# A change to a kernel

A Trainium2 kernel in raw Bass. Each change is traced through the code before it is run; then its result is given, and at the end why.

## The inputs

From the reference program:

~~~python
D_MODEL = 1024
BATCH = 1
SEQ = 512
DEPTH = 1
HEAD_DIM = 64
SWA_Q_HEADS = 8
SWA_KV_HEADS = 2
SWA_WINDOW = 128
FOX_HEADS = 8
BLOCK = 128
ROPE_THETA = 10000.0
N_EXPERTS = 32
TOP_K = 4
D_FF_EXPERT = D_MODEL
SWIGLU_LIMIT = 7.0
SWIGLU_ALPHA = 1.702
EPS = 1e-6
NEG = -1e30
ATTN_SCALE = HEAD_DIM ** -0.5
SWA_Q_W = SWA_Q_HEADS * HEAD_DIM
SWA_KV_W = SWA_KV_HEADS * HEAD_DIM
FOX_W = FOX_HEADS * HEAD_DIM
IN_SPLITS = (SWA_Q_W, SWA_KV_W, SWA_KV_W, FOX_W, FOX_W, FOX_W, FOX_HEADS, 2 * D_MODEL)
IN_W = SWA_Q_W + 2 * SWA_KV_W + 3 * FOX_W + FOX_HEADS + 2 * D_MODEL
kernel_name = "hybrid_swa_sink_fox_moe_block"
_drawn_inputs = setup_inputs
def setup_inputs(seed: int = 0) -> dict:
    key = jax.random.key(seed)
    ks = jax.random.split(key, 24)
    f32 = jnp.float32
    def nrm(k, shape, scale):
        return jax.random.normal(k, shape, f32) * scale
    L = DEPTH
    return {
        "x": nrm(ks[0], (BATCH, SEQ, D_MODEL), 1.0),
        "positions": (jnp.arange(SEQ, dtype=jnp.int32)[None, :]
                      + jax.random.randint(ks[1], (BATCH, 1), 0, 4096, dtype=jnp.int32)),
        "norm1_g": 1.0 + nrm(ks[2], (L, D_MODEL), 0.02),
        "w_in": nrm(ks[3], (L, D_MODEL, IN_W), D_MODEL ** -0.5),
        "b_forget": 3.0 + nrm(ks[4], (L, FOX_HEADS), 0.5),
        "b_gate": nrm(ks[5], (L, 2 * D_MODEL), 0.02),
        "q_norm_swa": 1.0 + nrm(ks[6], (L, HEAD_DIM), 0.02),
        "k_norm_swa": 1.0 + nrm(ks[7], (L, HEAD_DIM), 0.02),
        "sinks": nrm(ks[8], (L, SWA_Q_HEADS), 0.5),
        "q_norm_fox": 1.0 + nrm(ks[9], (L, HEAD_DIM), 0.02),
        "k_norm_fox": 1.0 + nrm(ks[10], (L, HEAD_DIM), 0.02),
        "w_o_swa": nrm(ks[11], (L, SWA_Q_W, D_MODEL), SWA_Q_W ** -0.5),
        "w_o_fox": nrm(ks[12], (L, FOX_W, D_MODEL), FOX_W ** -0.5),
        "w_out": nrm(ks[13], (L, D_MODEL, D_MODEL), D_MODEL ** -0.5),
        "norm2_g": 1.0 + nrm(ks[14], (L, D_MODEL), 0.02),
        "w_router": nrm(ks[15], (L, D_MODEL, N_EXPERTS), D_MODEL ** -0.5),
        "b_router": nrm(ks[16], (L, N_EXPERTS), 0.01),
        "w_gate_up": nrm(ks[17], (L, N_EXPERTS, D_MODEL, 2 * D_FF_EXPERT), D_MODEL ** -0.5),
        "b_gate_up": nrm(ks[18], (L, N_EXPERTS, 2 * D_FF_EXPERT), 0.01),
        "w_down": nrm(ks[19], (L, N_EXPERTS, D_FF_EXPERT, D_MODEL), D_FF_EXPERT ** -0.5),
        "b_down": nrm(ks[20], (L, N_EXPERTS, D_MODEL), 0.01),
    }
def setup_inputs(seed=0):
    import zlib
    import numpy as np
    out = dict(_drawn_inputs(seed))
    spreads = {}
    factors = {'b_gate': 4.408,
     'q_norm_swa': 3.457,
     'k_norm_swa': 3.969,
     'sinks': 31.057,
     'k_norm_fox': 3.563,
     'b_gate_up': 8.0,
     'b_down': 8.0}
    for name, (base, spread) in spreads.items():
        noise = np.random.default_rng([zlib.crc32(name.encode()), seed]).standard_normal(out[name].shape)
        drawn = base * np.exp(spread * noise) if base else spread * noise
        out[name] = __import__('jax').numpy.asarray(drawn.astype(out[name].dtype))
    for name, factor in factors.items():
        out[name] = (out[name] * factor).astype(out[name].dtype)
    return out
~~~

## The kernel

This version passes the check below. Parts that the changes do not touch are left out, as marked.

~~~python
from contextlib import ExitStack
import numpy as np
import concourse.bass as bass
from concourse import mybir
F32 = mybir.dt.float32
F32R = mybir.dt.float32r
BF16 = mybir.dt.bfloat16
I32 = mybir.dt.int32
ALU = mybir.AluOpType
ACT = mybir.ActivationFunctionType
AX = mybir.AxisListType
P = 128
HD = 64
ROPE_THETA = 10000.0
TOP_K = 4
LIMIT = 7.0
ALPHA = 1.702
EPS = 1e-6
NEG = -1e30
SCALE = HD ** -0.5
GW = 256
GROUP = 32
N_GROUPS = 3
SLOTS = GROUP * N_GROUPS
MAGIC = 12582912.0
TWO_PI = 2.0 * np.pi
# ... lines 27 to 29 left out
def bc(ap, axis, n):
    new = ap.unsqueeze(axis)
    shape = list(new.shape)
    shape[axis] = n
    return new.broadcast_to(shape)
def hybrid_block(nc, x, positions, norm1_g, w_in, b_forget, b_gate, q_norm_swa, k_norm_swa, sinks,
                 q_norm_fox, k_norm_fox, w_o_swa, w_o_fox, w_out, norm2_g, w_router, b_router,
                 w_gate_up, b_gate_up, w_down, b_down, out):
    T, D = x.shape[1:]
    NB, KD = T // P, D // P
    HF = b_forget.shape[1]
    HQ = sinks.shape[1]
    QW, FW = HQ * HD, HF * HD
    KV = (w_in.shape[2] - QW - 3 * FW - HF - 2 * D) // (2 * HD)
    KVW = KV * HD
    QKV = QW + 2 * KVW + 3 * FW
    E, F = w_gate_up.shape[1], w_down.shape[2]
    F2 = 2 * F
    assert (NB, KD, HQ, HF, KV, E, F, QKV) == (4, 8, 8, 8, 2, 32, 1024, 2304)
    KA, VA, QF = QW, QW + KVW, QW + 2 * KVW
    KF, VF = QF + FW, QF + 2 * FW
    FL, GATE = QKV, QKV + HF
    SWA_H, FOX_H = HQ + KV, 2 * HF
    N_QKV, N_GATE, N_O, N_OUT = QKV // GW, 2 * D // GW, D // GW, D // GW
    N_WIDE = N_QKV // 2
    QKV_OUT = N_WIDE + N_QKV % 2
    KH = KD // 2
    G_GATE, G_O = N_QKV, N_QKV + N_GATE
    G_OUT = G_O + N_O
    G_END = G_OUT + N_OUT
    SMALL, N_SMALL = 2 * GROUP, E // 2
    MAX_EXTRA = T * TOP_K // SMALL - 1
    LEVELS = -(-T // SMALL) - 1
    ITEMS = 2 * E + 2
    PAIRS = E // 2 - 1
    MAX_PAIRS = PAIRS + -(-MAX_EXTRA // 2)
# ... lines 66 to 70 left out
    with ExitStack() as ctx:
# ... lines 72 to 75 left out
            def __init__(self, size):
                self.start, self.end = Region.top, Region.top + size
                self.at = self.start
                Region.top = self.end
                assert self.end <= nc.sbuf_usable_end, (self.end, nc.sbuf_usable_end)
            def rewind(self, offset=0):
                self.at = self.start + offset
            def put(self, name, shape, dt=F32):
                size = int(np.prod(shape[1:])) * (2 if dt == BF16 else 4)
                t = nc.alloc_sbuf_tensor_at(name, shape, dt, offset=self.at)
                Region.offset[name] = self.at
                self.at += (size + 31) // 32 * 32
                assert self.at <= self.end, (name, self.at - self.end)
                return t
        def in_place_of(old, name, shape, dt=F32):
            return nc.alloc_sbuf_tensor_at(name, shape, dt, offset=Region.offset[old])
        K = 1024
# ... lines 93 to 121 left out
        x_tok = xreg.put("x_tok", [P, NB, D])
# ... lines 123 to 140 left out
        xg = r2.put("xg", [SLOTS, D])
        xT = r2.put("xT", [P, KD, SLOTS])
# ... lines 143 to 164 left out
        HN = SWA_H + FOX_H
        ident = const.put("ident", [P, P])
# ... lines 167 to 190 left out
        g2_near = const.put("g2_near", [P, KD])
# ... lines 192 to 226 left out
        put_even, put_even_b = in_place_of("upto", "put_even", [P, T], F32R), in_place_of("c_rows", "put_even_b", [P, T], F32R)
        put_odd = in_place_of("w_rt", "put_odd", [P, T], F32R)
# ... lines 229 to 275 left out
        gu_tok = r1.put("gu_tok", [P, N_GROUPS, F // 2])
        act_g = r1.put("act_g", [P, KD, SLOTS])
        act_u = r1.put("act_u", [P, KD, SLOTS])
        act_s = r1.put("act_s", [P, KD, SLOTS])
        gate_all = r1.put("gate_all", [P, ITEMS, 2])
        ps = ctx.enter_context(nc.psum_tensor("ps", [P, 8, 512], F32))
        xT_a = ps[:, 6, 0:5 * SLOTS].rearrange("p (k s) -> p k s", k=5)
        xT_b = ps[:, 7, 0:3 * SLOTS].rearrange("p (k s) -> p k s", k=3)
        list_v = ps[:, 3, 0:10].rearrange("p (a n) -> p a n", a=2)
        cnt_col, order_row, big_ps = ps[0:E, 4, 64:65], ps[0:1, 0, 0:E], ps[:, 0, E:2 * E]
        extra_ps = ps[:, 3, 128:128 + 3 * E].rearrange("p (a x) -> p a x", a=3)
        h2_dram = nc.dram_tensor("h2_dram", (T, D), F32, kind="Internal").ap()
        x_v = x[0].rearrange("(c p) d -> p c d", p=P)
        w_in_v = w_in[0].rearrange("(k p) n -> p k n", p=P)
        w_oa_v = w_o_swa[0].rearrange("(k p) n -> p k n", p=P)
# ... lines 291 to 294 left out
        def sem(name):
            return ctx.enter_context(nc.semaphore(name))
# ... lines 297 to 323 left out
        h2_ready, h2_stored = sem("h2_ready"), sem("h2_stored")
# ... lines 325 to 334 left out
        row_sum, gates_step = sem("row_sum"), sem("gates_step")
        sel_ready, list_ps, idx_ready, xg_in = sem("sel_ready"), sem("list_ps"), sem("idx_ready"), sem("xg_in")
        xT_ps, xT_ready = sem("xT_ps"), sem("xT_ready")
        gu_used = [sem(f"gu_used{q}") for q in range(KD // 2)]
        bank_done, rows_kept, gu_turned, gu_out = sem("bank_done"), sem("rows_kept"), sem("gu_turned"), sem("gu_out")
        g_ready, u_ready, sig_ready, gs_ready = sem("g_ready"), sem("u_ready"), sem("sig_ready"), sem("gs_ready")
        a_ready = sem("a_ready")
        dn_used = [sem(f"dn_used{j}") for j in (0, 1)]
        y_high, y_kept, put_ready = sem("y_high"), sem("y_kept"), sem("put_ready")
        sums_ps, sums_added, out_done = sem("sums_ps"), sem("sums_added"), sem("out_done")
        row_copied, turn = sem("row_copied"), sem("turn")
        x_raw, token_ready = sem("x_raw"), sem("token_ready")
        def groups(i):
            return N_GROUPS - i % 2
        def groups_before(i):
            return 3 * i - i // 2
        def lists_before(i):
            return 2 * i - i // 2
        def counted(per_pair, at, pair):
            return at if pair is None else pair * per_pair + at
        def gu_chunk(k):
            return gu_head[:, k, :] if k < 6 else gu_tail[:, k - 6, :]
        def dn_chunk(i, j):
            return (dn_odd0, dn_odd1)[j][:, :] if i % 2 else dn_even[:, j, :]
        def every_second(t):
            return slice(t // 2 * 2 * P + t % 2, (t // 2 + 1) * 2 * P, 2)
        def every_fourth(t):
            return slice(t // 4 * 4 * P + t % 4, (t // 4 + 1) * 4 * P, 4)
        units = [(c, b, h) for c in reversed(range(NB)) for b in (0, 1) for h in range(8)]
        NU = len(units)
        NP = NU // 2
        QKT = [(s, j) for s in range(4) for j in range((HQ // 2, KV, HF // 2, HF // 2)[s])]
        QKT_BANK = (4, 5, 2, 3)
        def turned(s, j):
            bank = ps[:, QKT_BANK[QKT.index((s, j)) % 4], :]
            return (qaT, kaT, qfT, kfT)[s][:, j, :], bank, (1.0, 1.0, g_fx[:, 0:1], g_fx[:, 1:2])[s]
        def width(n):
            c, fox, _ = units[n]
            return (c + 1) * P if fox else min(c + 1, 2) * P
        block = ctx.enter_context(nc.Block())
        @block.sync
        def _(sp):
            for c in range(NB):
                sp.dma_start(x_tok[:, c, :], x_v[:, c, :]).then_inc(x_in[c], 16)
            for g in range(G_END):
                if g >= 2:
# ... lines 381 to 385 left out
                elif g < G_O:
                    c0 = g * GW if g < G_GATE else GATE + (g - G_GATE) * GW
                    sp.dma_start(dst, w_in_v[:, :, c0:c0 + GW]).then_inc(s, 16)
                elif g < G_OUT:
                    c0 = (g - G_O) * GW
                    sp.dma_start(dst[:, 0:4], w_oa_v[:, :, c0:c0 + GW]).then_inc(s, 16)
                    sp.dma_start(dst[:, 4:8], w_ob_v[:, :, c0:c0 + GW]).then_inc(s, 16)
                else:
                    c0 = (g - G_OUT) * GW
                    sp.dma_start(dst, w_out_v[:, :, c0:c0 + GW]).then_inc(s, 16)
                if g == 0:
                    sp.dma_start(wfl[:, :, 0:HF], w_in_v[:, :, FL:FL + HF]).then_inc(wfl_in, 16)
# ... lines 398 to 412 left out
            def load_gu(e, q):
                src = w_gu_v[e, q] if isinstance(e, int) else w_gu_v[bass.ds(e, 1), q].rearrange("a p n -> (a p) n")
                two = gu_head[:, 2 * q:2 * q + 2, :] if q < 3 else gu_tail[:, :, :]
                sp.dma_start(two.rearrange("p a n -> p (a n)"), src).then_inc(gu_in[q], 16)
            def load_dn(e, i, j):
                src = w_dn_v[e, j] if isinstance(e, int) else w_dn_v[bass.ds(e, 1), j].rearrange("a p n -> (a p) n")
                sp.dma_start(dn_chunk(i, j), src).then_inc(dn_in[i % 2][j], 16)
# ... lines 420 to 434 left out
            e1 = sp.value_load(experts[0:1, 1:2], min_val=0, max_val=E - 1)
            sp.wait_ge(xg_in, 16)
            for j in (0, 1):
                load_dn(e1, 1, j)
            def gu_free(q, i, pair=None):
                if q < KD // 2 - 1:
                    sp.wait_ge(gu_used[q], counted(2, i, pair))
                else:
                    sp.wait_ge(bank_done, counted(5, groups_before(i), pair))
# ... lines 444 to 464 left out
            def then(ins):
                steps[0] += 1
                ins.then_inc(pool_step, 1)
                pool.wait_ge(pool_step, steps[0])
# ... lines 469 to 527 left out
            def gather(i):
                n = 2 * GROUP if i % 2 else SLOTS
                g.indirect_dma_start(out=xg[0:n, :], out_offset=None, in_=h2_dram[:, :],
                                     in_offset=bass.IndirectOffsetOnAxis(ap=idx_g[0:n, 0:1], axis=0)).then_inc(xg_in, 16)
            def put(table, n):
                g.tensor_scalar(table[:, :], token_of[:, :], put_row[:, n:n + 1], None, ALU.is_equal).then_inc(put_ready, 1)
# ... lines 534 to 584 left out
            def split_high(g):
                act.wait_ge(stage_in[g % 2], stage_waits[g])
                if g >= 2:
                    act.wait_ge(group_done, g - 1)
                sc.copy(st_h[:, g % 2], st_w[:, g % 2]).then_inc(split_hi, 1)
# ... lines 590 to 646 left out
            def keep_even_turned(m):
                act.wait_ge(pT_ps, m + 1)
                if m >= 2:
                    act.wait_ge(pv_done, m - 1)
                sc.copy(pT_sb[:, 0, 0:width(m)], ps[:, 4, 0:width(m)]).then_inc(pT_even, 1)
# ... lines 652 to 674 left out
            def keep_odd(k):
                act.wait_ge(h2T_ps, k + 1)
                sc.activation(h2T[:, k, :], ps[:, 5, :], ACT.Identity,
                              scale=vcol[:, 8 + k:9 + k]).then_inc(h2T_out[1], 1)
# ... lines 679 to 697 left out
            def keep_rows(i, pair=None):
                if i > 0:
                    act.wait_ge(gu_turned, counted(5, groups_before(i), pair))
                for n in range(groups(i)):
                    act.wait_ge(bank_done, counted(5, groups_before(i) + n + 1, pair))
                    sc.copy(gu_tok[:, n, :], ps[:, n, :]).then_inc(rows_kept, 1)
            def sigmoid(i, pair=None):
                s = slice(0, groups(i) * GROUP)
                act.wait_ge(g_ready, counted(2, i + 1, pair))
                if i > 0:
                    act.wait_ge(gs_ready, counted(2, i, pair))
                sc.activation(act_s[:, :, s], act_g[:, :, s], ACT.Sigmoid, scale=ALPHA).then_inc(sig_ready, 1)
            def weigh(i, pair=None):
                col = slice(i, i + 1) if pair is None else bass.ds(pair * 2 + i, 1)
                act.wait_ge(dn_used[1], counted(2, i + 1, pair))
                for a in (0,) if i % 2 else (0, 1):
                    ins = sc.activation(y_hi[i % 2 * 2 + a][:, :], ps[:, 4 + a, :], ACT.Identity,
                                        scale=gate_all[:, col, a:a + 1].rearrange("p a n -> p (a n)"))
                ins.then_inc(y_high, 1)
# ... lines 717 to 731 left out
        def _(dve):
            v = nc.vector
            steps = [0]
            def then(ins):
                steps[0] += 1
                ins.then_inc(dve_step, 1)
                dve.wait_ge(dve_step, steps[0])
            def split_low(g):
                dve.wait_ge(split_hi, g + 1)
                v.tensor_tensor(st_l[:, g % 2], st_w[:, g % 2], st_h[:, g % 2].bitcast(F32),
                                ALU.subtract).then_inc(split_lo, 1)
# ... lines 743 to 859 left out
            def finish_block(u):
                c, b, _ = units[8 * u]
                dve.wait_ge(probs, 8 * u + 8)
                sums = den[:, 8 * u:8 * u + 8]
                if b == 0:
                    dve.wait_ge(snk_exp, u // 2 + 1)
                    then(v.tensor_tensor(sums, sums, snk[:, :], ALU.add))
                then(v.reciprocal(rden[:, 8 * u:8 * u + 8], sums))
                dve.wait_ge(pv_done, 8 * u + 8)
                v.tensor_tensor(o_tok[:, c, b * QW:(b + 1) * QW].rearrange("p (h d) -> p h d", d=HD),
                                ps[:, 6 + b, :].rearrange("p (h d) -> p h d", d=HD),
                                bc(rden[:, 8 * u:8 * u + 8], 2, HD), ALU.mult).then_inc(o_out, 1)
# ... lines 872 to 899 left out
            def merge_low(j):
                dve.wait_ge(m_hi, j + 1)
                v.tensor_tensor(mT_l[:, j, :], merge_s[:, j % 2, :], mT_h[:, j, :].bitcast(F32),
                                ALU.subtract).then_inc(m_ready, 1)
# ... lines 904 to 923 left out
            def keep_even(k):
                dve.wait_ge(h2T_ps, k + 1)
                v.tensor_scalar(h2T[:, k, :], ps[:, 4, :], vcol[:, 8 + k:9 + k], None, ALU.mult).then_inc(h2T_out[0], 1)
# ... lines 927 to 954 left out
            least = bc(top8[:, :, TOP_K - 1], 2, E)
            v.tensor_tensor(r_ex[:, :, :], lg[:, :, :], bc(top8[:, :, 0], 2, E), ALU.subtract).then_inc(r_shifted, 1)
            v.tensor_tensor(r_eq[:, :, :], lg[:, :, :], least, ALU.is_equal)
            then(v.tensor_tensor(r_gt[:, :, :], lg[:, :, :], least, ALU.is_gt))
# ... lines 959 to 977 left out
            def item(i, pair):
                return slice(i, i + 1) if pair is None else bass.ds(pair * 2 + i, 1)
            def choose(i, e, pair=None):
                n = 1 if i % 2 else 2
                for c in range(NB):
                    ins = v.tensor_scalar(sel[:, c, 0:n], slot_of[:, 0:n, :], first_place[:, item(i, pair)],
                                          slot_tab[:, c, e], ALU.add, ALU.is_equal)
                ins.then_inc(sel_ready, 1)
            def pick(i, e, pair=None):
                dve.wait_ge(list_ps, counted(2, i, pair))
                v.tensor_copy(row_now[:, :, :], row_tab[:, :, bass.ds(e, 1), :].rearrange("p c a t -> p c (a t)"))
                choose(i, bass.ds(e, 1), pair)
            def keep_gates(i, pair=None):
                n = 1 if i % 2 else 2
                own_gates = gate_all[:, item(i, pair), 0:n].rearrange("p a n -> p (a n)")
                then_gates(v.tensor_reduce(own_gates, list_v[:, 0:n, 2:5], AX.X, ALU.add), i, 1, pair)
                then_gates(v.scalar_tensor_tensor(out=own_gates, in0=place_of[:, 0:n], scalar=low_place[:, item(i, pair)],
                                                  in1=own_gates, op0=ALU.is_ge, op1=ALU.mult), i, 2, pair)
                v.scalar_tensor_tensor(out=own_gates, in0=place_of[:, 0:n], scalar=end_place[:, item(i, pair)],
                                       in1=own_gates, op0=ALU.is_lt, op1=ALU.mult)
            def then_gates(ins, i, step, pair):
                ins.then_inc(gates_step, 1)
                dve.wait_ge(gates_step, counted(4, 2 * i + step, pair))
            def index(i, pair=None):
                n = 1 if i % 2 else 2
                dve.wait_ge(list_ps, counted(2, i + 1, pair))
                if i > 0:
                    dve.wait_ge(xg_in, counted(32, 16 * i, pair))
                v.tensor_reduce(row_f[:, 0:n], list_v[:, 0:n, 0:2], AX.X, ALU.add).then_inc(row_sum, 1)
                dve.wait_ge(row_sum, counted(2, i + 1, pair))
                v.tensor_copy(idx_g[0:2 * GROUP, :], row_f[0:2 * GROUP, 0:1])
                if i % 2 == 0:
                    v.tensor_copy(idx_g[2 * GROUP:SLOTS, :], row_f[2 * GROUP:SLOTS, 1:2])
                v.tensor_copy(row_all[:, item(i, pair), 0:n].rearrange("p a n -> p (a n)"), row_f[:, 0:n]).then_inc(idx_ready, 1)
            def move_first_rows():
                dve.wait_ge(x_raw, 1)
                v.tensor_tensor(xT[:, 0:5, :], xT_a, bc(g2_near[:, 0:5], 2, SLOTS), ALU.mult)
                v.tensor_tensor(xT[:, 5:KD, :], xT_b, bc(g2_near[:, 5:KD], 2, SLOTS), ALU.mult).then_inc(xT_ready, 1)
            def turn_rows(i, pair=None):
                rows = slice(0, groups(i) * GROUP)
                dve.wait_ge(xg_in, counted(32, 16 * i + 16, pair))
                dve.wait_ge(bank_done, counted(5, groups_before(i), pair))
                near = xg[:, :].rearrange("s (k p a) -> s p k a", p=P, a=2)
                for n in range(groups(i)):
                    s = slice(n * GROUP, (n + 1) * GROUP)
                    for q in range(4):
                        r = slice(q * GROUP, (q + 1) * GROUP)
                        ins = v.transpose(xT[r, :, s].rearrange("r (k a) s -> r k a s", a=2),
                                          near[s, r].rearrange("s p k a -> s k a p"))
                ins.then_inc(x_raw, 1)
                dve.wait_ge(x_raw, counted(2, i + 1, pair))
                v.tensor_tensor(xT[:, :, rows], xT[:, :, rows], bc(g2_near[:, :], 2, groups(i) * GROUP), ALU.mult).then_inc(xT_ready, 1)
            def activate(i, e, pair=None):
                at = bgu[:, e, :] if isinstance(e, int) else bgu[:, bass.ds(e, 1), :].rearrange("p a j -> p (a j)")
                rows = slice(0, groups(i) * GROUP)
                if i > 0:
                    dve.wait_ge(a_ready, counted(2, i, pair))
                for n in range(groups(i)):
                    s = slice(n * GROUP, (n + 1) * GROUP)
                    halves = ps[:, n, :].rearrange("p (a k s) -> p a k s", a=2, s=GROUP)
                    dve.wait_ge(gu_turned, counted(5, groups_before(i) + n + 1, pair))
                    v.tensor_tensor(act_g[:, :, s], halves[:, 0], bc(at[:, 0:KD], 2, GROUP), ALU.add)
                    ins = v.tensor_tensor(act_u[:, :, s], halves[:, 1], bc(at[:, KD:2 * KD], 2, GROUP), ALU.add)
                ins.then_inc(gu_out, 1)
                dve.wait_ge(gu_out, counted(2, i + 1, pair))
                v.tensor_scalar(act_g[:, :, rows], act_g[:, :, rows], LIMIT, None, ALU.min).then_inc(g_ready, 1)
                v.tensor_scalar(act_u[:, :, rows], act_u[:, :, rows], LIMIT, -LIMIT, ALU.min, ALU.max).then_inc(u_ready, 1)
                dve.wait_ge(sig_ready, counted(2, i + 1, pair))
                v.tensor_tensor(act_g[:, :, rows], act_g[:, :, rows], act_s[:, :, rows], ALU.mult).then_inc(gs_ready, 1)
                dve.wait_ge(gs_ready, counted(2, i + 1, pair))
                dve.wait_ge(u_ready, counted(2, i + 1, pair))
                if i > 0:
                    dve.wait_ge(dn_used[1], counted(2, i, pair))
                v.scalar_tensor_tensor(out=aT[:, :, rows], in0=act_u[:, :, rows], scalar=1.0, in1=act_g[:, :, rows],
                                       op0=ALU.add, op1=ALU.mult).then_inc(a_ready, 1)
            def keep_low(i, pair=None):
                col = slice(i, i + 1) if pair is None else bass.ds(pair * 2 + i, 1)
                dve.wait_ge(y_high, counted(2, i + 1, pair))
                for a in (0,) if i % 2 else (0, 1):
                    n = i % 2 * 2 + a
                    ins = v.scalar_tensor_tensor(out=y_lo[n][:, :], in0=ps[:, 4 + a, :],
                                                 scalar=gate_all[:, col, a:a + 1].rearrange("p a n -> p (a n)"),
                                                 in1=y_hi[n][:, :].bitcast(F32), op0=ALU.mult, op1=ALU.subtract)
                ins.then_inc(y_kept, 1)
            def add_sums(c, n):
                dve.wait_ge(sums_ps, n)
                v.tensor_tensor(x_tok[:, c, :], x_tok[:, c, :], ps[:, 6:8, :].rearrange("p h n -> p (h n)"),
                                ALU.add).then_inc(sums_added, 1)
            def add_bias(c):
                for m in (2 * c, 2 * c + 1):
                    n0 = m % 2 * 512
                    dve.wait_ge(bdn_ps, m + 1)
                    v.tensor_tensor(x_tok[:, c, n0:n0 + 512], x_tok[:, c, n0:n0 + 512], ps[:, 4 + m % 2, :],
                                    ALU.add).then_inc(bdn_out, 1)
            dve.wait_ge(slots_ready, 1)
            choose(0, slice(0, 1))
            then(v.reciprocal(zsum[:, :], zsum[:, :]))
            v.tensor_tensor(r_gt[:, :, :], r_ex[:, :, :], bc(zsum[:, :], 2, E), ALU.mult).then_inc(gates_ready, 1)
            index(0)
            dve.wait_ge(cnt_ps, 1)
# ... lines 1078 to 1095 left out
            dve.wait_ge(h2_stored, 16 * NB)
            keep_gates(0)
            add_bias(0)
            dve.wait_ge(order_ready, 1)
            e = dve.value_load(experts[0:1, 1:2], min_val=0, max_val=E - 1)
            pick(1, e)
            move_first_rows()
            then(v.scalar_tensor_tensor(out=cnt[:, :], in0=big_row[:, :], scalar=-1.0 * GROUP, in1=cnt[:, :],
                                        op0=ALU.mult, op1=ALU.add))
            then(v.tensor_tensor(over[:, :, :], bc(cnt[:, :], 2, LEVELS), bc(levels[:, :], 1, E), ALU.is_gt))
            then(v.tensor_reduce(ext[:, :], over[:, :, :], AX.X, ALU.add))
            then(v.tensor_tensor_scan(ext_in[:, :], ext[:, :], zeros[:, :], 0.0, ALU.add, ALU.add))
            then(v.tensor_tensor(ext_ex[:, :], ext_in[:, :], ext[:, :], ALU.subtract))
# ... lines 1109 to 1141 left out
            add_bias(3)
            dve.wait_ge(bdn_out, 8)
            dve.sem_inc(y_kept, 1)
            dve.sem_inc(sums_added, 1)
            index(2)
            keep_gates(2)
            turn_rows(1)
            activate(0, 0)
            n_pairs = dve.value_load(pairs[0:1, 0:1], min_val=PAIRS, max_val=MAX_PAIRS)
            with dve.Fori(0, n_pairs) as pair:
                for i in (1, 2):
                    e = dve.value_load(experts[0:1, bass.ds(pair * 2 + i, 1)], min_val=0, max_val=E - 1)
                    later = dve.value_load(experts[0:1, bass.ds(pair * 2 + (i + 2), 1)], min_val=0, max_val=E - 1)
                    pick(i + 2, later, pair)
                    if i == 2:
                        for c in range(NB):
                            add_sums(c, pair * 4 + (c + 1))
                    index(i + 2, pair)
                    keep_gates(i + 2, pair)
                    turn_rows(i + 1, pair)
                    activate(i, e, pair)
                    keep_low(i - 1, pair)
            keep_low(0, n_pairs)
            for c in range(NB):
                add_sums(c, n_pairs * 4 + (c + 1))
            e = dve.value_load(experts[0:1, bass.ds(n_pairs * 2 + 1, 1)], min_val=0, max_val=E - 1)
            activate(1, e, n_pairs)
            keep_low(1, n_pairs)
            for c in range(NB):
                dve.wait_ge(sums_added, n_pairs * 4 + (c + 2))
                add_sums(c, n_pairs * 4 + (c + 5))
        @block.tensor
        def _(pe):
            pe.wait_ge(ident_done, 1)
            pe.wait_ge(rows_in, 64)
            pe.transpose(ps[:, 6, 0:32], vec_rows[:, :], ident[0:32, 0:32]).then_inc(rows_ps, 1)
            for j in range(2 * KD):
                ins = pe.transpose(ps[:, 7, j * E:(j + 1) * E], bgu_rows[:, every_fourth(j)], ident[0:E, 0:E])
            ins.then_inc(rows_ps, 1)
            for k in range(KD):
# ... lines 1182 to 1187 left out
                ins.then_inc(hT_ps, 1)
            def rows_times_group(dst, xh, xl, wh, wl, waits):
                n = xh.shape[1]
                for k in range(n):
                    if waits:
                        pe.wait_ge(m_ready, k + 1)
                    pe.matmul(dst, xh[:, k], wh[:, k], start=(k == 0), stop=False)
                    pe.matmul(dst, xh[:, k], wl[:, k], start=False, stop=False)
                    ins = pe.matmul(dst, xl[:, k], wh[:, k], start=False, stop=(k == n - 1))
                return ins
            def group_times_rows(dst, wh, wl, xh, xl):
                n = wh.shape[1]
                for k in range(n):
                    pe.matmul(dst, wh[:, k], xh[:, k], start=(k == 0), stop=False)
                    pe.matmul(dst, wh[:, k], xl[:, k], start=False, stop=False)
                    ins = pe.matmul(dst, wl[:, k], xh[:, k], start=False, stop=(k == n - 1))
                return ins
            def token_group(bank, buffer, xh, xl, waits=False):
                for c in range(NB):
                    dst = ps[:, bank + c // 2, c % 2 * GW:(c % 2 + 1) * GW]
                    s = slice(c * P, (c + 1) * P)
                    ins = rows_times_group(dst, xh[:, :, s], xl[:, :, s], st_h[:, buffer], st_l[:, buffer],
                                           waits and c == 0)
                ins.then_inc(group_done, 1)
            def wide_half(w, half):
                k0 = half * KH
                for c in range(NB):
# ... lines 1215 to 1225 left out
            for w in range(N_WIDE):
                if w >= 2:
                    pe.wait_ge(group_out, w - 1)
                for half in (0, 1):
                    pe.wait_ge(split_lo, 2 * w + half + 1)
                    wide_half(w, half)
            pe.wait_ge(wfl_ready, 1)
# ... lines 1233 to 1245 left out
            def gate_group(b):
                for d in (0, 1):
                    s = slice(d * P, (d + 1) * P)
                    ins = group_times_rows(ps[:, 2 * b + d, :], st_h[:, b, :, s], st_l[:, b, :, s], hT_h, hT_l)
                ins.then_inc(group_done, 1)
# ... lines 1251 to 1303 left out
            def unit_transposes(n):
                pe.wait_ge(probs, n + 1)
                if n >= 2:
                    pe.wait_ge((pT_even, pT_odd)[n % 2], n // 2)
                for kb in range(width(n) // P):
                    ins = pe.transpose(ps[:, 4 + n % 2, kb * P:(kb + 1) * P], p_sb[:, n % 4, kb * P:(kb + 1) * P], ident[:, :])
                ins.then_inc(pT_ps, 1)
            def unit_values(n):
                c, fox, h = units[n]
                u, nk = n // 8, width(n) // P
                pe.wait_ge((pT_even, pT_odd)[n % 2], n // 2 + 1)
                if n % 8 == 0 and u >= 2:
                    pe.wait_ge(o_out, u - 1)
                v0 = VF + h * HD if fox else VA + h // (HQ // KV) * HD
                for kb in range(nk):
                    ins = pe.matmul(ps[:, 6 + fox, h * HD:(h + 1) * HD], pT_sb[:, n % 2, kb * P:(kb + 1) * P],
                                    tok[:, c + 1 - nk + kb, v0:v0 + HD], start=(kb == 0), stop=(kb == nk - 1))
                ins.then_inc(pv_done, 1)
# ... lines 1322 to 1354 left out
            def turn_x1(m):
                pe.wait_ge(x1_ready, m + 1)
                for k in (2 * m, 2 * m + 1):
                    if k >= 2:
                        pe.wait_ge(h2T_out[k % 2], k // 2)
                    for c in range(NB):
                        ins = pe.transpose(ps[:, 4 + k % 2, c * P:(c + 1) * P], x_tok[:, c, k * P:(k + 1) * P], ident[:, :])
                    ins.then_inc(h2T_ps, 1)
            def route(m):
                for half in (0, 1):
                    pe.wait_ge(h2T_out[half], m + 1)
                if m % 2 == 0:
                    return
                for k in range(2 * m - 2, 2 * m + 2):
                    rows = slice(k % 4 * E, (k % 4 + 1) * E)
                    ins = pe.matmul(ps[rows, 6, :], w_rt[:, k, :], h2T[:, k, :], start=(m == 1), stop=(m == N_OUT - 1))
                if m == N_OUT - 1:
                    ins.then_inc(lgT_ps, 1)
# ... lines 1373 to 1389 left out
            def keep_warm(n):
                for _ in range(n):
                    pe.matmul(ps[:, 2, :], ones_b[:, :], warm_b[:, :], start=True, stop=True)
# ... lines 1393 to 1411 left out
            def lists(i, pair=None):
                pe.wait_ge(sel_ready, counted(2, i + 1, pair))
                if i > 0:
                    pe.wait_ge(idx_ready, counted(2, i, pair))
                for a in (0,) if i % 2 else (0, 1):
                    for c in range(NB):
                        ins = pe.matmul(list_v[:, a, :], sel[:, c, a, :], row_now[:, c, :], start=(c == 0), stop=(c == NB - 1))
                ins.then_inc(list_ps, 1)
            def turn_first_rows():
                pe.wait_ge(xg_in, 16)
                for k in range(KD):
                    dst = xT_a[:, k, :] if k < 5 else xT_b[:, k - 5, :]
                    ins = pe.transpose(dst, xg[:, every_second(k)], ident[0:SLOTS, 0:SLOTS])
                ins.then_inc(x_raw, 1)
            def sums(parts, c, pair, n):
                pe.wait_ge(sums_added, n)
                for at, (table, y) in enumerate(parts):
                    for half in (y_hi[y], y_lo[y]):
                        for h in (0, 1):
                            rows = slice(h * HD, (h + 1) * HD)
                            ins = pe.matmul(ps[:, 6 + h, :], table[rows, c * P:(c + 1) * P], half[rows, :],
                                            start=(at == 0 and half is y_hi[y]),
                                            stop=(at == len(parts) - 1 and half is y_lo[y]))
                return ins
            def pair_sums(c, pair):
                if c == 0:
                    pe.wait_ge(y_kept, pair * 2 + 2)
                    pe.wait_ge(put_ready, pair * 3 + 3)
                ins = sums(((put_odd, 2), (put_even, 0), (put_even_b, 1)), c, pair, pair * 4 + (c + 1))
                ins.then_inc(sums_ps, 1)
            def bias_rows(c):
                pe.wait_ge(gateT_ready, 1)
                pe.wait_ge(b_dn_in, 2 * 16 * NB)
                for m in (2 * c, 2 * c + 1):
                    if m >= 2:
                        pe.wait_ge(bdn_out, m - 1)
                    pe.matmul(ps[:, 4 + m % 2, :], gateT[c * E:(c + 1) * E, :],
                              b_dn[m % 2][c * E:(c + 1) * E, :], start=True, stop=True).then_inc(bdn_ps, 1)
            def gate_up(i, pair=None):
                pe.wait_ge(xT_ready, counted(2, i + 1, pair))
                if i > 0:
                    pe.wait_ge(gu_out, counted(2, i, pair))
                for k in range(KD):
                    if k % 2 == 0:
                        pe.wait_ge(gu_in[k // 2], counted(32, i * 16 + 16, pair))
                    for n in range(groups(i)):
                        for j in range(4):
                            ins = pe.matmul(ps[j * GROUP:(j + 1) * GROUP, n, :], xT[:, k, n * GROUP:(n + 1) * GROUP],
                                            gu_chunk(k)[:, j * 512:(j + 1) * 512], start=(k == 0), stop=(k == KD - 1))
                        if k == KD - 1:
                            ins.then_inc(bank_done, 1)
                    if k % 2 and k < KD - 1:
                        ins.then_inc(gu_used[k // 2], 1)
                    if i == 2 and k % 2:
                        pair_sums(k // 2, pair)
                    if i == 0 and k == 1:
                        lists(1)
                    if i == 0 and k in (2, 4, 5):
                        bias_rows((k + 1) // 2)
                    if i == 0 and k == 3:
                        extras()
            def extras():
                pe.wait_ge(extra_ready, 1)
                pe.wait_ge(gates_step, 3)
                for a, col in enumerate((x_expert, x_first, x_low)):
                    ins = pe.matmul(extra_ps[:, a, :], col[:, :].broadcast_to([E, P]), eyes[0:E, :], start=True, stop=True)
                ins.then_inc(extra_ps_done, 1)
            def turn_gate_up(i, pair=None):
                for n in range(groups(i)):
                    pe.wait_ge(rows_kept, counted(5, groups_before(i) + n + 1, pair))
                    out_v = ps[:, n, :].rearrange("p (j c s) -> p c j s", j=4, c=4)
                    for c in range(4):
                        ins = pe.transpose(out_v[:, c], gu_tok[:, n, every_fourth(c)], ident[:, :])
                    ins.then_inc(gu_turned, 1)
            def down(i, pair=None):
                pe.wait_ge(a_ready, counted(2, i + 1, pair))
                pe.wait_ge(y_kept, counted(2, i + 1, pair))
                for j in (0, 1):
                    pe.wait_ge(dn_in[i % 2][j], counted(16, i // 2 * 16 + 16, pair))
                    for k in range(4):
                        for u in range(4):
                            ins = pe.matmul(ps[u * GROUP:(u + 1) * GROUP, 4, :],
                                            aT[:, 4 * j + k, u % 2 * GROUP:(u % 2 + 1) * GROUP],
                                            dn_chunk(i, j)[:, k * D + u // 2 * 512:k * D + (u // 2 + 1) * 512],
                                            start=(j == 0 and k == 0), stop=(j == 1 and k == 3))
                    if i % 2 == 0:
                        for k in (0, 2):
                            for u in range(4):
                                ku = k + u % 2
                                ins = pe.matmul(ps[u * GROUP:(u + 1) * GROUP, 5, :], aT[:, 4 * j + ku, 2 * GROUP:],
                                                dn_chunk(i, j)[:, ku * D + u // 2 * 512:ku * D + (u // 2 + 1) * 512],
                                                start=(j == 0 and k == 0), stop=(j == 1 and k == 2))
                    ins.then_inc(dn_used[j], 1)
# ... lines 1505 to 1510 left out
            pe.wait_ge(gates_ready, 1)
            pe.transpose(ps[:, 5, 0:P], r_gt[:, :, :].rearrange("p c e -> p (c e)"), ident[:, :]).then_inc(gateT_ps, 1)
            keep_warm(4)
            pe.wait_ge(ranked, 1)
            pe.matmul(order_row, tok_f[0:E, 0:1], at_place[:, :], start=True, stop=True)
            pe.matmul(big_ps, big_col[:, :].broadcast_to([E, P]), eyes[0:E, :], start=True, stop=True).then_inc(order_ps, 1)
            keep_warm(4)
            pe.wait_ge(rows0_ready, 1)
            pe.wait_ge(idx_ready, 1)
            for a in (0, 1):
                for c in range(NB):
                    ins = pe.matmul(list_v[:, a, 2:5], sel[:, c, a, :], row_tab[:, c, 0, 2:5], start=(c == 0), stop=(c == NB - 1))
            ins.then_inc(gates0_ps, 1)
            bias_rows(0)
            keep_warm(6)
            turn_first_rows()
            keep_warm(6)
            gate_up(0)
            lists(2)
            turn_gate_up(0)
            pe.wait_ge(items_ready, 1)
            n_pairs = pe.value_load(pairs[0:1, 0:1], min_val=PAIRS, max_val=MAX_PAIRS)
            with pe.Fori(0, n_pairs) as pair:
                for i in (1, 2):
                    gate_up(i, pair)
                    lists(i + 2, pair)
                    turn_gate_up(i, pair)
                    down(i - 1, pair)
            down(0, n_pairs)
            gate_up(1, n_pairs)
            for c in range(NB):
                pair_sums(c, n_pairs)
            turn_gate_up(1, n_pairs)
            down(1, n_pairs)
            pe.wait_ge(y_kept, n_pairs * 2 + 3)
            pe.wait_ge(put_ready, n_pairs * 3 + 4)
            for c in range(NB):
                sums(((put_odd, 2),), c, n_pairs, n_pairs * 4 + (c + 5)).then_inc(sums_ps, 1)
_INS = ["x", "positions", "norm1_g", "w_in", "b_forget", "b_gate", "q_norm_swa", "k_norm_swa", "sinks",
        "q_norm_fox", "k_norm_fox", "w_o_swa", "w_o_fox", "w_out", "norm2_g", "w_router", "b_router",
        "w_gate_up", "b_gate_up", "w_down", "b_down"]
def kernel(**inputs):
    import numpy as _np
    import concourse.bacc as _bacc
# ... lines 1555 to 1557 left out
    for name in _INS:
        a = _np.ascontiguousarray(inputs[name])
        arrays[f"in_{name}_dram"] = a
        args.append(nc.dram_tensor(f"in_{name}_dram", a.shape, mybir.dt.from_np(a.dtype), kind="ExternalInput").ap())
    args.append(nc.dram_tensor("out_0_dram", inputs["x"].shape, F32, kind="ExternalOutput").ap())
# ... lines 1563 to 1566 left out
~~~

## The check

Each version is built for the chip and then run in the instruction-level simulator with its race detector on. The run must end, and the outputs must be finite and agree with the reference within bounds. A version can fail by a data race, a semaphore race, a deadlock, NaN or inf, wrong values, a read of memory that it has not written, or a refusal by the build. The simulator fills memory that was never written with NaN and refuses most reads of bytes that still belong to an earlier tile.

## Change 1, to the kernel above

~~~diff
--- before.py
+++ after.py
@@ -279,9 +279,12 @@
         act_s = r1.put("act_s", [P, KD, SLOTS])
         gate_all = r1.put("gate_all", [P, ITEMS, 2])
         ps = ctx.enter_context(nc.psum_tensor("ps", [P, 8, 512], F32))
+        SUM_STEPS = (1, 3, 5, 6)
+        SUM_BANKS = slice(3, 6, 2)
+        LAST_BANKS = (slice(0, 2), slice(2, 4), slice(6, 8), slice(4, 6))
         xT_a = ps[:, 6, 0:5 * SLOTS].rearrange("p (k s) -> p k s", k=5)
         xT_b = ps[:, 7, 0:3 * SLOTS].rearrange("p (k s) -> p k s", k=3)
-        list_v = ps[:, 3, 0:10].rearrange("p (a n) -> p a n", a=2)
+        list_v = ps[:, 7, 320:330].rearrange("p (a n) -> p a n", a=2)
         cnt_col, order_row, big_ps = ps[0:E, 4, 64:65], ps[0:1, 0, 0:E], ps[:, 0, E:2 * E]
         extra_ps = ps[:, 3, 128:128 + 3 * E].rearrange("p (a x) -> p a x", a=3)
         h2_dram = nc.dram_tensor("h2_dram", (T, D), F32, kind="Internal").ap()
@@ -342,7 +345,7 @@
         dn_used = [sem(f"dn_used{j}") for j in (0, 1)]
         y_high, y_kept, put_ready = sem("y_high"), sem("y_kept"), sem("put_ready")
         sums_ps, sums_added, out_done = sem("sums_ps"), sem("sums_added"), sem("out_done")
-        row_copied, turn = sem("row_copied"), sem("turn")
+        row_copied, turn, rows_seen = sem("row_copied"), sem("turn"), sem("rows_seen")
         x_raw, token_ready = sem("x_raw"), sem("token_ready")
         def groups(i):
             return N_GROUPS - i % 2
@@ -1009,24 +1012,12 @@
                 if i % 2 == 0:
                     v.tensor_copy(idx_g[2 * GROUP:SLOTS, :], row_f[2 * GROUP:SLOTS, 1:2])
                 v.tensor_copy(row_all[:, item(i, pair), 0:n].rearrange("p a n -> p (a n)"), row_f[:, 0:n]).then_inc(idx_ready, 1)
-            def move_first_rows():
-                dve.wait_ge(x_raw, 1)
-                v.tensor_tensor(xT[:, 0:5, :], xT_a, bc(g2_near[:, 0:5], 2, SLOTS), ALU.mult)
-                v.tensor_tensor(xT[:, 5:KD, :], xT_b, bc(g2_near[:, 5:KD], 2, SLOTS), ALU.mult).then_inc(xT_ready, 1)
-            def turn_rows(i, pair=None):
+            def move_rows(i, pair=None):
                 rows = slice(0, groups(i) * GROUP)
-                dve.wait_ge(xg_in, counted(32, 16 * i + 16, pair))
-                dve.wait_ge(bank_done, counted(5, groups_before(i), pair))
-                near = xg[:, :].rearrange("s (k p a) -> s p k a", p=P, a=2)
-                for n in range(groups(i)):
-                    s = slice(n * GROUP, (n + 1) * GROUP)
-                    for q in range(4):
-                        r = slice(q * GROUP, (q + 1) * GROUP)
-                        ins = v.transpose(xT[r, :, s].rearrange("r (k a) s -> r k a s", a=2),
-                                          near[s, r].rearrange("s p k a -> s k a p"))
-                ins.then_inc(x_raw, 1)
                 dve.wait_ge(x_raw, counted(2, i + 1, pair))
-                v.tensor_tensor(xT[:, :, rows], xT[:, :, rows], bc(g2_near[:, :], 2, groups(i) * GROUP), ALU.mult).then_inc(xT_ready, 1)
+                v.tensor_tensor(xT[:, 0:5, rows], xT_a[:, :, rows], bc(g2_near[:, 0:5], 2, groups(i) * GROUP), ALU.mult)
+                v.tensor_tensor(xT[:, 5:KD, rows], xT_b[:, :, rows], bc(g2_near[:, 5:KD], 2, groups(i) * GROUP),
+                                ALU.mult).then_inc(xT_ready, 1)
             def activate(i, e, pair=None):
                 at = bgu[:, e, :] if isinstance(e, int) else bgu[:, bass.ds(e, 1), :].rearrange("p a j -> p (a j)")
                 rows = slice(0, groups(i) * GROUP)
@@ -1059,10 +1050,10 @@
                                                  scalar=gate_all[:, col, a:a + 1].rearrange("p a n -> p (a n)"),
                                                  in1=y_hi[n][:, :].bitcast(F32), op0=ALU.mult, op1=ALU.subtract)
                 ins.then_inc(y_kept, 1)
-            def add_sums(c, n):
+            def add_sums(c, n, banks=SUM_BANKS):
                 dve.wait_ge(sums_ps, n)
-                v.tensor_tensor(x_tok[:, c, :], x_tok[:, c, :], ps[:, 6:8, :].rearrange("p h n -> p (h n)"),
-                                ALU.add).then_inc(sums_added, 1)
+                v.tensor_tensor(x_tok[:, c, :].rearrange("p (h n) -> p h n", h=2), x_tok[:, c, :].rearrange("p (h n) -> p h n", h=2),
+                                ps[:, banks, :], ALU.add).then_inc(sums_added, 1)
             def add_bias(c):
                 for m in (2 * c, 2 * c + 1):
                     n0 = m % 2 * 512
@@ -1099,7 +1090,7 @@
             dve.wait_ge(order_ready, 1)
             e = dve.value_load(experts[0:1, 1:2], min_val=0, max_val=E - 1)
             pick(1, e)
-            move_first_rows()
+            move_rows(0)
             then(v.scalar_tensor_tensor(out=cnt[:, :], in0=big_row[:, :], scalar=-1.0 * GROUP, in1=cnt[:, :],
                                         op0=ALU.mult, op1=ALU.add))
             then(v.tensor_tensor(over[:, :, :], bc(cnt[:, :], 2, LEVELS), bc(levels[:, :], 1, E), ALU.is_gt))
@@ -1145,7 +1136,7 @@
             dve.sem_inc(sums_added, 1)
             index(2)
             keep_gates(2)
-            turn_rows(1)
+            move_rows(1)
             activate(0, 0)
             n_pairs = dve.value_load(pairs[0:1, 0:1], min_val=PAIRS, max_val=MAX_PAIRS)
             with dve.Fori(0, n_pairs) as pair:
@@ -1158,7 +1149,7 @@
                             add_sums(c, pair * 4 + (c + 1))
                     index(i + 2, pair)
                     keep_gates(i + 2, pair)
-                    turn_rows(i + 1, pair)
+                    move_rows(i + 1, pair)
                     activate(i, e, pair)
                     keep_low(i - 1, pair)
             keep_low(0, n_pairs)
@@ -1169,7 +1160,7 @@
             keep_low(1, n_pairs)
             for c in range(NB):
                 dve.wait_ge(sums_added, n_pairs * 4 + (c + 2))
-                add_sums(c, n_pairs * 4 + (c + 5))
+                add_sums(c, n_pairs * 4 + (c + 5), LAST_BANKS[c])
         @block.tensor
         def _(pe):
             pe.wait_ge(ident_done, 1)
@@ -1417,19 +1408,24 @@
                     for c in range(NB):
                         ins = pe.matmul(list_v[:, a, :], sel[:, c, a, :], row_now[:, c, :], start=(c == 0), stop=(c == NB - 1))
                 ins.then_inc(list_ps, 1)
-            def turn_first_rows():
-                pe.wait_ge(xg_in, 16)
+            def turn_rows(i, pair=None):
+                pe.wait_ge(xg_in, counted(32, 16 * i + 16, pair))
+                if i > 0:
+                    pe.wait_ge(xT_ready, counted(2, i, pair))
+                pe.wait_ge(gates_step, counted(4, 2 * i + 3, pair) if i > 0 else 1)
+                pe.sem_inc(rows_seen, 1)
+                n = groups(i) * GROUP
                 for k in range(KD):
-                    dst = xT_a[:, k, :] if k < 5 else xT_b[:, k - 5, :]
-                    ins = pe.transpose(dst, xg[:, every_second(k)], ident[0:SLOTS, 0:SLOTS])
+                    dst = xT_a[:, k, 0:n] if k < 5 else xT_b[:, k - 5, 0:n]
+                    ins = pe.transpose(dst, xg[0:n, every_second(k)], ident[0:n, 0:n])
                 ins.then_inc(x_raw, 1)
-            def sums(parts, c, pair, n):
+            def sums(parts, c, n, banks=SUM_BANKS):
                 pe.wait_ge(sums_added, n)
                 for at, (table, y) in enumerate(parts):
                     for half in (y_hi[y], y_lo[y]):
                         for h in (0, 1):
                             rows = slice(h * HD, (h + 1) * HD)
-                            ins = pe.matmul(ps[:, 6 + h, :], table[rows, c * P:(c + 1) * P], half[rows, :],
+                            ins = pe.matmul(ps[:, banks, :][:, h], table[rows, c * P:(c + 1) * P], half[rows, :],
                                             start=(at == 0 and half is y_hi[y]),
                                             stop=(at == len(parts) - 1 and half is y_lo[y]))
                 return ins
@@ -1437,7 +1433,7 @@
                 if c == 0:
                     pe.wait_ge(y_kept, pair * 2 + 2)
                     pe.wait_ge(put_ready, pair * 3 + 3)
-                ins = sums(((put_odd, 2), (put_even, 0), (put_even_b, 1)), c, pair, pair * 4 + (c + 1))
+                ins = sums(((put_odd, 2), (put_even, 0), (put_even_b, 1)), c, pair * 4 + (c + 1))
                 ins.then_inc(sums_ps, 1)
             def bias_rows(c):
                 pe.wait_ge(gateT_ready, 1)
@@ -1447,7 +1443,7 @@
                         pe.wait_ge(bdn_out, m - 1)
                     pe.matmul(ps[:, 4 + m % 2, :], gateT[c * E:(c + 1) * E, :],
                               b_dn[m % 2][c * E:(c + 1) * E, :], start=True, stop=True).then_inc(bdn_ps, 1)
-            def gate_up(i, pair=None):
+            def gate_up(i, pair=None, last=False):
                 pe.wait_ge(xT_ready, counted(2, i + 1, pair))
                 if i > 0:
                     pe.wait_ge(gu_out, counted(2, i, pair))
@@ -1462,8 +1458,8 @@
                             ins.then_inc(bank_done, 1)
                     if k % 2 and k < KD - 1:
                         ins.then_inc(gu_used[k // 2], 1)
-                    if i == 2 and k % 2:
-                        pair_sums(k // 2, pair)
+                    if (i == 2 or last) and k in SUM_STEPS:
+                        pair_sums(SUM_STEPS.index(k), pair)
                     if i == 0 and k == 1:
                         lists(1)
                     if i == 0 and k in (2, 4, 5):
@@ -1486,6 +1482,8 @@
             def down(i, pair=None):
                 pe.wait_ge(a_ready, counted(2, i + 1, pair))
                 pe.wait_ge(y_kept, counted(2, i + 1, pair))
+                if i == 0:
+                    pe.wait_ge(sums_added, counted(4, 1, pair))
                 for j in (0, 1):
                     pe.wait_ge(dn_in[i % 2][j], counted(16, i // 2 * 16 + 16, pair))
                     for k in range(4):
@@ -1523,10 +1521,11 @@
             ins.then_inc(gates0_ps, 1)
             bias_rows(0)
             keep_warm(6)
-            turn_first_rows()
+            turn_rows(0)
             keep_warm(6)
             gate_up(0)
             lists(2)
+            turn_rows(1)
             turn_gate_up(0)
             pe.wait_ge(items_ready, 1)
             n_pairs = pe.value_load(pairs[0:1, 0:1], min_val=PAIRS, max_val=MAX_PAIRS)
@@ -1535,17 +1534,16 @@
                     gate_up(i, pair)
                     lists(i + 2, pair)
                     turn_gate_up(i, pair)
+                    turn_rows(i + 1, pair)
                     down(i - 1, pair)
             down(0, n_pairs)
-            gate_up(1, n_pairs)
-            for c in range(NB):
-                pair_sums(c, n_pairs)
+            gate_up(1, n_pairs, last=True)
             turn_gate_up(1, n_pairs)
             down(1, n_pairs)
             pe.wait_ge(y_kept, n_pairs * 2 + 3)
             pe.wait_ge(put_ready, n_pairs * 3 + 4)
             for c in range(NB):
-                sums(((put_odd, 2),), c, n_pairs, n_pairs * 4 + (c + 5)).then_inc(sums_ps, 1)
+                sums(((put_odd, 2),), c, n_pairs * 4 + 5, LAST_BANKS[c]).then_inc(sums_ps, 1)
 _INS = ["x", "positions", "norm1_g", "w_in", "b_forget", "b_gate", "q_norm_swa", "k_norm_swa", "sinks",
         "q_norm_fox", "k_norm_fox", "w_o_swa", "w_o_fox", "w_out", "norm2_g", "w_router", "b_router",
         "w_gate_up", "b_gate_up", "w_down", "b_down"]
~~~

### Trace

**Step 1: hunks in order.**
- Constants: `SUM_STEPS`, `SUM_BANKS = slice(3, 6, 2)` (banks 3 and 5), `LAST_BANKS`; `list_v` goes from bank 3 to bank 7, columns 320:330.
- New semaphore `rows_seen`.
- DVE: `move_first_rows` and `turn_rows` become `move_rows`, reading banks 6 and 7 for every item; the `xg_in` and `bank_done` waits go.
- `add_sums` reads a bank slice; the three call sites follow.
- PE: `turn_rows` for every item, incrementing `x_raw`; `sums` takes banks.
- `gate_up` has `last` and puts sums at k = 1, 3, 5, 6.
- `down(0)` gains a `sums_added` wait.
- PE order: `turn_rows(1)` after `lists(2)`, `turn_rows(i + 1)` before `down(i - 1)`; the tail is rewritten.

**Step 2: columns and shapes.** `xT_a` is 5*96 = 480 fp32 in bank 6, `xT_b` 288 in bank 7, and `list_v` sits at 320..329, so no bytes overlap. `slice(3, 6, 2)` yields 3 and 5, so `ps[:, banks, :]` is [128, 2, 512] and `[:, h]` gives one bank. Both sides of `add_sums` are [128, 2, 512], with one PSUM input. For odd items n = 64: `xg[0:64, every_second(k)]` is [64, 128], the identity [64, 64], the target [128, 64]; `move_rows` reads exactly `rows` = 0:64.

**Step 3: does the new transpose give the same layout?** The old view "(k p a)" put column 256k + 2p + a in chunk 2k + a. `every_second(t)` starts at t//2*256 + t%2 with step 2, the same column. The layouts agree.

**Step 4: bank 7 shared by lists and transposes.** Can PE write it while DVE reads? `turn_rows(0)` waits `gates_step` ≥ 1, the first reduce of `keep_gates(0)`, which is the last `list_v` read and follows `index(0)`. For i = 1 the wait is 5, and `keep_gates(2)` step 1 is 2*2+1 = 5. For i = 2 in pair p it is 4p+7, which is `keep_gates(3)`; for i = 3, 4p+9, `keep_gates(4)`. Each pair adds 4 steps, after 6 from items 0 to 2. The values match.

The opposite direction: `lists(i + 2)` writes bank 7 after `gate_up(i)`, which waited `xT_ready` ≥ 2p+i+1, so `move_rows(i)` has read its rows. Against the preceding gate read, `lists(3)` follows `turn_rows(1)`, which waited for 5; `lists(2)` follows `extras()`, which waits for 3; `lists(1)` follows `turn_rows(0)`. All three orders hold.

Accumulation: each `list_v[:, a]` finishes its four matmuls before the next `start`; the PSUM page of the Trainium skill says such a start clears bits and not data, so the finished columns survive.

**Step 5: xT and xg reuse.** `move_rows(i)` lost its `bank_done` wait. Its `x_raw` count comes from a transpose issued after `gate_up(i - 1)`, and the PSUM page states that MATMULs start and complete in program order, so the readers of `xT` are finished. The removed `xg_in` wait reappears on PE as `counted(32, 16 * i + 16, pair)`. `x_raw` still rises once per item, so a gather that waits for it stays protected; the lines holding the gather's wait are left out. `turn_rows(i)` also waits `xT_ready` ≥ 2p+i, closing the overwrite of banks 6 and 7.

**Step 6: sums in banks 3 and 5.** `down(0, p)` writes bank 5. Its new wait is 4p+1: one initial increment plus four additions per pair, so all earlier additions have read bank 5. For p = 0 the value 1 comes from `dve.sem_inc(sums_added, 1)`. Then `pair_sums(0)` in `gate_up(2, p)` waits `y_kept` ≥ 2p+2, given by `keep_low(0, p)`, which itself waits `y_high`; ACT and DVE have left bank 5. `down(1)` writes only bank 4. Bank 3 held `extra_ps`; its reader is in left-out lines, while the first sum needs DVE to have finished `keep_low(0, 0)`.

Could `add_sums(3)` still be reading when `down(1)` writes bank 4 between its banks? `turn_rows(3)` waits for `keep_gates(4)`, which follows the additions on DVE, and bank 4 is not read by them anyway.

The source `y_hi[2]` is rewritten only after `dn_used[1]` of `down(1)`, later than the sum at k = 6.

**Step 7: cycles.** First trip: PE runs `gate_up(0)`, `lists(2)`, `turn_rows(1)`. DVE reaches `index(2)` after `add_bias(3)`, whose rows come at k = 5, so 5 is reached and `x_raw` 2 follows. At the start, `turn_rows(0)` needs `keep_gates(0)`, behind `h2_stored`, which precedes any use of the transposed rows; `gates0_ps` is incremented earlier on PE.

Middle trip, i = 1: PE does `gate_up(1)`, `lists(3)`, `turn_gate_up(1)`, then waits for `keep_gates(3)`; DVE reaches it from `lists(3)` alone, then `move_rows(2)`, `activate(1)`, `keep_low(0)`. PE goes to `down(0)`, whose `a_ready` 2p+1 was set earlier. At i = 2 the four additions run against `gate_up(2)`, before DVE gets to `index(4)`. No loop arises in printed lines.

Tail: `gate_up(1, n)` now waits inside k = 1 for `y_kept` ≥ 2n+2, hence for `weigh(0, n)`. If ACT issued `keep_rows(1, n)` first, `bank_done` would never come. The ACT order is left out; the printed DVE order, `keep_low(0, n_pairs)` before `activate(1, ...)`, requires `weigh(0)` ahead of `sigmoid(1)` only. The point stays open.

**Step 8: last sums.** Pair sums end at `sums_added` = 1 + 4n + 4 = 4n+5, the value all four now wait for. `sums_ps` stands at 4n+4, and c = 0..3 raise it to 4n+5..4n+8, which `add_sums` waits for. Banks (0,1), (2,3), (6,7), (4,5) are disjoint. Banks 0 and 1 were read by `activate(1)` and bank 4 by `weigh`/`keep_low(1)`, all before `y_kept` 2n+3; banks 3 and 5 were released by 4n+5; banks 6 and 7 by the last `xT_ready` and gate read. DVE's 4n+c+2 is met already and orders `x_tok`.

**Step 9: leftovers.** `rows_seen` is only incremented, so no wait can be met wrongly. The first list matmuls now go to bank 7 at a point in left-out lines; whether another engine still reads bank 7 there cannot be seen.

**Step 10: weighing.** No printed line yields a fault. The riskiest access is the transposes and list matmuls sharing bank 7, closed by `pe.wait_ge(gates_step, counted(4, 2 * i + 3, pair) if i > 0 else 1)` together with `xT_ready`. Remaining doubt lies in the unseen ACT tail order and early bank 7 use. The forecast is that the version should pass.

Verdict before the run: it passes the check (chance of passing: 80 in 100).

### Result

The version passed the check.

## Why change 1 passed

A near version failed with a data race:

~~~text
PsumBankConflict: PSUM bank conflict (core 0): PE WRITE(ps) and the earlier DVE READ(ps) both use PSUM bank 7, partitions 0-31, and nothing orders them: the earlier instruction is DVE instruction #369 and engine PE is only synchronized with DVE instructions through #366.
Prior Instruction I-2160 : DVE TensorReduce wait:S[h2_stored]>=64 out=[dt.float32@gate_all_213_set:[[132, 128], [1, 2]]] in=[dt.float32@ps_set+3906:[[4096, 128], [5, 2], [1, 3]]] op=AluOpType.add axis=AxisListType.X  update:S[gates_step]++1
[cut]
~~~

From that version to this one (the hunks that bear on the fault; 7 others are left out):

~~~diff
--- before.py
+++ after.py
@@ -1412,4 +1413,6 @@
                 if i > 0:
                     pe.wait_ge(xT_ready, counted(2, i, pair))
+                pe.wait_ge(gates_step, counted(4, 2 * i + 3, pair) if i > 0 else 1)
+                pe.sem_inc(rows_seen, 1)
                 n = groups(i) * GROUP
                 for k in range(KD):
~~~

The easiest place to break is PSUM bank 7. The change moves `list_v` to `ps[:, 7, 320:330]`, in the same bank as `xT_b`, which PE transposes now rewrite for every item. The columns are disjoint (0 to 287 against 320 to 329). That does not help: the PSUM page says engines collide by bank and 32-partition quadrant, even at disjoint columns.

The near version's message shows this. The DVE TensorReduce waits for `h2_stored` >= 64, increments `gates_step` and reads from 3906 = 7*512 + 322. That is `list_v[:, 0:n, 2:5]`, the first reduce of `keep_gates(0)`. It is DVE instruction #369, while PE was synchronized only through #366. The PE write is not named; it is likely the bank 7 part of `turn_rows(0)`, because the near version's `turn_rows` lacked any wait on that reduce.

This version adds `pe.wait_ge(gates_step, counted(4, 2 * i + 3, pair) if i > 0 else 1)`. The value 1 is exactly that reduce's increment. Later items wait for 5, 4p+7 and 4p+9, the first steps of `keep_gates(2)`, `keep_gates(3)` and `keep_gates(4)`. In the other direction, `xT_ready` makes PE wait for DVE's read of the transposed rows before bank 7 is written again.

On a chip. No chip run of this version is shown, and a pass in the simulator leaves that open.

The trace in hindsight. The forecast was right. Step 4 decided it: it tied each `gates_step` value to the reduce that reads `list_v`, the ordering whose lack the near run shows.

Step 7 is false in "DVE reaches it from `lists(3)` alone". Before `keep_gates(3)`, `index(3, pair)` also waits `xg_in` for 32p + 48, the gather of item 2. The gather's own waits are left out. In the first trip PE has already issued `turn_rows(1)`, so the printed lines still show no cycle.

Steps 7 and 9 left open ACT's tail order and the first use of bank 7. The passing run settles both for the simulator: it ended, with no conflict reported. Step 5's gather protection rested on left-out lines too.

To carry over. When a PSUM view is moved into a bank that another engine rewrites, check an ordering for every read of that view, the first item's included, by bank and not by column; here the added wait reaches the increment of the `keep_gates` reduce that reads `list_v`.
